# A change to a kernel

A Trainium2 kernel in raw Bass. Each change is traced through the code before it is run; then its result is given, and at the end why.

## The inputs

From the reference program:

~~~python
D_MODEL = 1024
BATCH = 1
SEQ = 512
DEPTH = 2
EPS = 1e-6
RWKV_HEADS = 8
RWKV_HEAD_DIM = 64
RWKV_DIM = RWKV_HEADS * RWKV_HEAD_DIM
DECAY_LORA = 64
AAA_LORA = 64
GATE_LORA = 160
RWKV_IN = 3 * RWKV_DIM + DECAY_LORA + AAA_LORA + GATE_LORA
GN_EPS = 64e-5
MLA_HEADS = 4
MLA_NOPE = 64
MLA_ROPE = 32
MLA_QK = MLA_NOPE + MLA_ROPE
MLA_V = 64
MLA_DIM = MLA_HEADS * MLA_V
Q_LORA = 192
KV_LORA = 128
MLA_IN = Q_LORA + KV_LORA + MLA_ROPE
ROPE_THETA = 10000.0
Q_BLOCK = 128
GMLP_GROUPS = 4
GMLP_GROUP_DIM = 64
GMLP_DIM = GMLP_GROUPS * GMLP_GROUP_DIM
CHUNK = 128
GMLP_IN = 2 * GMLP_DIM
N_IN = RWKV_IN + MLA_IN + GMLP_IN
D_MIX = RWKV_DIM + MLA_DIM + GMLP_DIM
MEM_TOKENS = 256
MEM_HEADS = 4
MEM_HEAD_DIM = 64
MEM_DIM = MEM_HEADS * MEM_HEAD_DIM
N_GROUPS = 4
EXPERTS_PER_GROUP = 8
N_EXPERTS = N_GROUPS * EXPERTS_PER_GROUP
TOP_K = 2
D_EXPERT = 512
MOE_BLOCK = 128
kernel_name = 'hybrid_rwkv7_mla_gmlp_memxattn_hmoe'
~~~

The reference program's inputs, by name, type and shape:

~~~text
x: float32 [1, 512, 1024]
mem: float32 [1, 256, 1024]
positions: int32 [1, 512]
norm_mix_g: float32 [2, 1024]
w_in: float32 [2, 1024, 2688]
shift_mu: float32 [2, 1824]
rwkv_w0: float32 [2, 512]
rwkv_w_up: float32 [2, 64, 512]
rwkv_a0: float32 [2, 512]
rwkv_a_up: float32 [2, 64, 512]
rwkv_g_up: float32 [2, 160, 512]
rwkv_k_k: float32 [2, 512]
rwkv_k_a: float32 [2, 512]
rwkv_r_k: float32 [2, 8, 64]
rwkv_ln_g: float32 [2, 512]
rwkv_ln_b: float32 [2, 512]
mla_q_norm_g: float32 [2, 192]
mla_w_uq: float32 [2, 192, 384]
mla_kv_norm_g: float32 [2, 128]
mla_w_ukv: float32 [2, 128, 512]
mla_q_g: float32 [2, 96]
mla_k_g: float32 [2, 96]
gmlp_v_norm_g: float32 [2, 256]
gmlp_ws: float32 [2, 4, 128, 128]
gmlp_b: float32 [2, 4, 128]
w_out: float32 [2, 1024, 1024]
mem_norm_g: float32 [1024]
mem_w_kv: float32 [1024, 512]
mem_k_g: float32 [64]
norm_mem_g: float32 [2, 1024]
mem_w_q: float32 [2, 1024, 256]
mem_q_g: float32 [2, 64]
mem_w_o: float32 [2, 256, 1024]
norm_ffn_g: float32 [2, 1024]
moe_w_group: float32 [2, 1024, 4]
moe_b_group: float32 [2, 4]
moe_w_expert: float32 [2, 1024, 32]
moe_b_expert: float32 [2, 32]
moe_w1: float32 [2, 32, 1024, 512]
moe_w3: float32 [2, 32, 1024, 512]
moe_w2: float32 [2, 32, 512, 1024]
~~~

## The kernel

This version passes the check below. Parts that the changes do not touch are left out, as marked.

~~~python
import numpy as np
import concourse.bass as bass
from concourse import mybir
from contextlib import ExitStack
F32 = mybir.dt.float32
I32 = mybir.dt.int32
ALU = mybir.AluOpType
ACT = mybir.ActivationFunctionType
AX = mybir.AxisListType.X
P = 128
DEPTH, SEQ, D = 2, 512, 1024
NT = SEQ // P
KD = D // P
MEM = 256
RC = 4
RH, RN = 8, 64
HEADS = 4
QK, NOPE, HALF = 96, 64, 16
# ... lines 19 to 21 left out
CAP = 64
EPS, GN_EPS = 1e-6, 64e-5
# ... lines 24 to 42 left out
class Chain:
    def __init__(self, sem):
        self.sem, self.n = sem, 0
    def on(self, eng):
        def step(ins):
            self.n += 1
            ins.then_inc(self.sem, 1)
            eng.wait_ge(self.sem, self.n)
        return step
def build(nc, xT_d, memT_d, pos_d, inv_d, colp_d, memcol_d, w_in_d, lora_d, gup_d, gup2_d, wuq_d, wukv_d, wsT_d,
          gb_d, w_out_d, wkv_d, wm_d, wr_d, br_d, we_d, out_d):
    ctx = ExitStack()
    with ctx:
        ys_d = nc.dram_tensor("expert_rows", (NE * CAP, D), F32, kind="Internal").ap()
        def sb(name, shape, dt=F32):
            return ctx.enter_context(nc.sbuf_tensor(name, shape, dt))
        stage = []
        held = [ExitStack()]
        def sem(name):
            stage.append(held[0].enter_context(nc.semaphore(name)))
            return stage[-1]
# ... lines 64 to 81 left out
        B = [ctx.enter_context(nc.psum_tensor(f"bank{i}", [P, 512], F32)) for i in range(8)]
        xT = sb("xT", [P, KD, SEQ])
        hT = sb("hT", [P, KD, SEQ])
        ring = sb("ring", [P, 6, 4096])
        arena = sb("arena", [P, 10880])
        ident = sb("ident", [P, P])
        ones_mean = sb("ones_mean", [P, P])
        ones = sb("ones", [P, P])
        head_sum = sb("head_sum", [P, P])
        head_mean = sb("head_mean", [P, P])
        before = sb("before", [P, P])
        mask4 = sb("mask4", [P, 4, P])
        causal = sb("causal", [P, P])
# ... lines 95 to 100 stand in the diff
        colp = sb("colp", [P, NCOL])
        half0 = sb("half0", [P, 12])
        lora_w = sb("lora_w", [P, 512])
        gup_w = sb("gup_w", [P, 512])
        gup2_w = sb("gup2_w", [32, 512])
        wuq = sb("wuq", [P, 2, HEADS * QK])
        wukv = sb("wukv", [P, 512])
        wr = sb("wr", [P, KD, NG + NE])
        brb = sb("brb", [P, NG + NE])
        memKT = sb("memKT", [P, 2, MEM])
        memV = sb("memV", [P, 2, MEM])
# ... lines 112 to 118 stand in the diff
        kT = arena[:, 2048:4096].rearrange("p (c t) -> p c t", c=RC)
        vT = arena[:, 4096:6144].rearrange("p (c t) -> p c t", c=RC)
        lora = arena[:, 6144:6656]
# ... lines 122 to 128 left out
        def ring_view(unit, first, n):
            return ring[:, unit, first:first + n]
        def fours(ap):
            return ap.rearrange("p (c t) -> p c t", c=RC)
# ... lines 133 to 138 left out
        s_gp = sem("pool_order")
# ... lines 140 to 147 left out
        vch, ach, gch = Chain(s_vc), Chain(s_ac), Chain(s_gp)
# ... lines 149 to 152 left out
        with nc.Block() as block:
            @block.sync
            def _(eng):
                eng.dma_start(xT[:, :, :], xT_d).then_inc(s_in, 16)
                eng.dma_start(memx, memT_d).then_inc(s_in, 16)
                eng.dma_start(memcol, memcol_d).then_inc(s_in, 16)
                eng.dma_start(wkv, wkv_d).then_inc(s_in, 16)
                eng.dma_start(smalli[:, 0:NT], pos_d).then_inc(s_in, 16)
                eng.dma_start(small[:, 0:HALF], inv_d).then_inc(s_in, 16)
                eng.wait_ge(s_in, 16 * 6)
            @block.gpsimd
            def _(eng):
                g = gch.on(eng)
                def fill(t, v):
                    g(eng.memset(t, v))
                def keep(t, pattern, base, cm, op, other):
                    g(eng.affine_select(out=t, in_=t, compare_op=op, fill=other, base=base, pattern=pattern,
                                        channel_multiplier=cm))
                fill(ident[:, :], 0.0)
                keep(ident[:, :], [[-1, P]], 0, 1, ALU.not_equal, 1.0)
                fill(ones[:, :], 1.0)
                fill(ones_mean[:, :], 1.0 / D)
                for t, v in ((head_sum, 1.0), (head_mean, 1.0 / RN)):
                    fill(t[:, :], 0.0)
                    fill(t[0:64, 0:64], v)
                    fill(t[64:128, 64:128], v)
                fill(before[:, :], 1.0)
                keep(before[:, :], [[1, P]], 0, -1, ALU.is_gt, 0.0)
                fill(mask4[:, :, :], 1.0)
# ... lines 182 to 185 left out
                fill(causal[:, :], 0.0)
                keep(causal[:, :], [[-1, P]], 0, 1, ALU.is_ge, -BIG)
                fill(pair1[:, :], 0.0)
                v = pair1[:, :].rearrange("p (a b) -> p a b", b=2)[:, :, 0]
                keep(v, [[-2, 64]], -1, 1, ALU.not_equal, 1.0)
                fill(lvl[:, :, :], 1.0)
                for L in range(6):
                    b = 2 << L
# ... lines 194 to 199 stand in the diff
                g(eng.iota(slot_iota[:, :], pattern=[[1, SEQ]], base=0, channel_multiplier=0,
                           allow_small_or_imprecise_dtypes=True))
                g(eng.iota(slot0[:, :], pattern=[[CAP, NE]], base=0, channel_multiplier=0,
                           allow_small_or_imprecise_dtypes=True))
                fill(epsc[:, 0:1], EPS)
                fill(epsc[:, 1:2], GN_EPS)
                fill(epsc[:, 2:3], 0.0)
                eng.sem_inc(s_gc, 1)
            @block.vector
            def _(eng):
                v = vch.on(eng)
                eng.wait_ge(s_in, 16 * 6)
                pf = small[:, 16:20]
                v(eng.tensor_copy(pf, smalli[:, 0:NT]))
                ang, kq, ang2 = small[:, 32:96], small[:, 96:160], small[:, 160:224]
                v(eng.tensor_tensor(ang.rearrange("p (i j) -> p i j", i=NT),
                                    pf.unsqueeze(2).to_broadcast([P, NT, HALF]),
                                    small[:, 0:HALF].unsqueeze(1).to_broadcast([P, NT, HALF]), ALU.mult))
# ... lines 218 to 230 left out
                eng.sem_inc(s_done, 1)
# ... lines 232 to 244 left out
            def _(eng):
# ... lines 246 to 254 left out
                eng.activation(small[:, 256:512], B[0][:, 0:MEM], ACT.Sqrt, bias=epsc[:, 0:1]).then_inc(s_mrt, 1)
# ... lines 256 to 265 left out
                eng.activation(krs[:, 1, :], B[5][:, 0:MEM], ACT.Sqrt, bias=epsc[:, 0:1]).then_inc(s_mrt, 1)
# ... lines 267 to 294 left out
        s_vc, s_ac, s_gp = layer_sem("dve_order_l"), layer_sem("act_order_l"), layer_sem("pool_order_l")
        vch, ach, gch = Chain(s_vc), Chain(s_ac), Chain(s_gp)
# ... lines 297 to 304 left out
        with nc.Fori(0, DEPTH) as layer:
# ... lines 306 to 328 left out
            def norm_root(eng, n0):
                eng.wait_ge(s_nm, n0 + 1)
                eng.activation(rs4, B[7][:, 0:NT], ACT.Sqrt, bias=epsc[:, 0:1]).then_inc(s_rt, 1)
# ... lines 332 to 337 left out
            def norm_scale(eng, n0, gain):
                eng.wait_ge(s_rt, n0 + 1)
                eng.reciprocal(rs4, rs4).then_inc(s_rr, 1)
                eng.wait_ge(s_rb, n0 + 1)
                for k in range(KD):
                    eng.scalar_tensor_tensor(out=hT[:, k, :], in0=xT[:, k, :], scalar=col(gain, k), in1=B[4][:, :],
                                             op0=ALU.mult, op1=ALU.mult).then_inc(s_h, 1)
# ... lines 345 to 350 stand in the diff
                                            ident[:, :], start=True, stop=True)
                return last
# ... lines 353 to 358 left out
            ring_flat = ring[:, :, :].rearrange("p u n -> p (u n)")
# ... lines 360 to 362 left out
            for c in range(RC):
                dest[c], dest[4 + c], dest[8 + c] = rT[:, c, :], kT[:, c, :], vT[:, c, :]
            NPAR = 7
            X4, X3 = [fours(ring_view(1, 2048 * z, 2048)) for z in range(2)]
            X1, X5 = [fours(ring_view(0, 2048 * z, 2048)) for z in range(2)]
            X2, X6 = [fours(ring_view(2, 2048 * z, 2048)) for z in range(2)]
            AT, bonus = [fours(ring_view(3, 2048 * z, 2048)) for z in range(2)]
            BT = fours(ring_view(5, 2048, 2048))
            kk_sq = BT
            mid = small[:, 0:16].rearrange("p (c n) -> p c n", c=RC)
            lastr = small[:, 16:32].rearrange("p (c n) -> p c n", c=RC)
            fexp = small[:, 32:44].rearrange("p (c n) -> p c n", c=RC)
            sg2 = small[0:32, 64:576]
            s_b1, s_b2, s_b3 = sem("kk_squared"), sem("kk_summed"), sem("kk_floored")
# ... lines 377 to 383 stand in the diff
            def flat(ap):
                return ap.rearrange("p c t -> p (c t)")
# ... lines 386 to 390 left out
            with nc.Block() as block:
                @block.sync
                def _(eng):
                    eng.dma_start(colp[:, :], colp_d[lay].rearrange("a p n -> p (a n)")).then_inc(s_col, 16)
                    for c in (3, 1, 0, 2, 4, 5):
                        c0, w = UNIT_AT[c], UNIT_W[c]
                        eng.dma_start(ins_flat[c], w_in_d[lay, :, KD * c0:KD * (c0 + w)].rearrange("a p n -> p (a n)")
                                      ).then_inc(s_win[c], 16)
                    eng.dma_start(lora_w[:, :], lora_d[lay].rearrange("a p n -> p (a n)")).then_inc(s_par, 16)
                    eng.dma_start(gup_w[:, :], gup_d[lay].rearrange("a p n -> p (a n)")).then_inc(s_par, 16)
                    eng.dma_start(gup2_w[:, :], gup2_d[lay].rearrange("a p n -> p (a n)")).then_inc(s_par, 16)
                    eng.dma_start(wuq[:, :, :], wuq_d[lay].rearrange("a p k n -> p (a k) n")).then_inc(s_par, 16)
                    eng.dma_start(wukv[:, :], wukv_d[lay].rearrange("a p n -> p (a n)")).then_inc(s_par, 16)
                    eng.dma_start(wr[:, :, :], wr_d[lay].rearrange("a p k n -> p (a k) n")).then_inc(s_par, 16)
                    eng.dma_start(brb[:, :], br_d[lay].broadcast_to([P, NG + NE])).then_inc(s_par, 16)
# ... lines 406 to 413 stand in the diff
                    def evict(n):
                        j = TILE_ORDER[n]
                        _, w, _, shifted = TILE[j]
                        eng.wait_ge(s_pj, n + 1)
                        if shifted:
# ... lines 419 to 421 left out
                            eng.activation(shp[:, m % 2, 1:SEQ + 1], B[n % 4][:, :], ACT.Copy).then_inc(s_pad, 1)
# ... lines 423 to 429 left out
                    eng.activation(half0[:, 0:8], colp[:, COLS["w0"]:COLS["w0"] + 8], ACT.Copy, scale=0.5)
                    eng.wait_ge(s_sh, 1)
                    a(eng.activation(lora[0:64, :], lora[0:64, :], ACT.Tanh))
                    eng.sem_inc(s_b5, 1)
                    for n in range(2, 6):
                        evict(n)
                    for c in range(RC):
                        eng.wait_ge(s_ap, c + 1)
                        eng.activation(X4[:, c, :], B[4 + c][:, :], ACT.Tanh, scale=0.5,
                                       bias=half0[:, 4 + c:5 + c]).then_inc(s_ta, 1)
                    evict(6)
                    for c in range(RC):
                        eng.wait_ge(s_wp, c + 1)
                        eng.activation(X3[:, c, :], B[4 + c][:, :], ACT.Tanh, scale=0.5,
                                       bias=half0[:, c:c + 1]).then_inc(s_th, 1)
                    for n in range(7, 10):
                        evict(n)
                    eng.wait_ge(s_b1, 4)
# ... lines 448 to 454 stand in the diff
                    eng.activation(flat(X6), flat(X6), ACT.Exp).then_inc(s_ex, 1)
                    eng.activation(flat(X3), flat(X5), ACT.Exp).then_inc(s_ex, 1)
                    eng.activation(fexp, fexp, ACT.Exp).then_inc(s_ex, 1)
                    evict(14)
                    eng.activation(flat(X2), flat(X5), ACT.Exp, scale=-1.0).then_inc(s_ex, 1)
                    evict(15)
                    eng.wait_ge(s_sh, 15)
                    eng.activation(gd, gd, ACT.Tanh, scale=0.5)
                    a(eng.activation(sg2, t14[0:32, :], ACT.Tanh, scale=0.5))
                    eng.sem_inc(s_b8, 1)
# ... lines 465 to 471 left out
                def _(eng):
                    v = vch.on(eng)
# ... lines 474 to 489 left out
                    eng.wait_ge(s_gp, 1)
# ... lines 491 to 499 left out
                    for c in range(RC):
                        eng.tensor_scalar(X1[:, c, :], kT[:, c, :], col("k_k", c), None, ALU.mult).then_inc(s_b1, 1)
                    for c in range(RC):
# ... lines 503 to 508 left out
                    v(eng.tensor_tensor(chunks(X5), chunks(X5),
                                        small[:, 0:16].unsqueeze(2).to_broadcast([P, 16, P]), ALU.subtract))
# ... lines 511 to 520 stand in the diff
                        last = eng.tensor_tensor(X1[:, c, :], X1[:, c, :], B[4 + c][:, :], ALU.mult)
                    last.then_inc(s_kn, 1)
                    shift(12)
# ... lines 524 to 530 left out
                    v(eng.scalar_tensor_tensor(out=flat(AT), in0=flat(X1), scalar=-1.0, in1=flat(X6),
                                               op0=ALU.mult, op1=ALU.mult))
                    v(eng.tensor_tensor(flat(X1), flat(X1), flat(X4), ALU.mult))
                    for c in range(RC):
# ... lines 535 to 538 left out
                    for c in range(RC):
# ... lines 540 to 549 left out
                    for c in range(RC):
                        eng.wait_ge(s_bs, 2 + c)
                        v(eng.tensor_tensor(bonus[:, c, :], B[4 + c][:, :], vT[:, c, :], ALU.mult))
                @block.tensor
                def _(eng):
                    def lora_a():
                        eng.wait_ge(s_par, 16 * NPAR)
                        eng.wait_ge(s_sh, 1)
                        for c in range(RC):
                            nc.tensor.matmul(B[4 + c][:, :], lora_w[64:128, c * P:(c + 1) * P], lora[64:128, :],
                                             start=True, stop=True).then_inc(s_ap, 1)
                    def lora_decay():
                        eng.wait_ge(s_b5, 1)
                        for c in range(RC):
                            eng.wait_ge(s_ta, c + 1)
                            nc.tensor.matmul(B[4 + c][:, :], lora_w[0:64, c * P:(c + 1) * P], lora[0:64, :], start=True,
                                             stop=True).then_inc(s_wp, 1)
# ... lines 567 to 583 stand in the diff
                            eng.wait_ge(s_bp, c + 1)
                            nc.tensor.matmul(B[4 + c][:, :], head_sum[:, :], X4[:, c, :], start=True,
                                             stop=True).then_inc(s_bs, 1)
                    norm_mean(eng, 0, nrm_acc)
                    norm_spread(eng, 0)
                    between = {5: lora_a, 6: lora_decay, 10: kk_sums, 11: kk_spread, NTILE + 1: bonus_sums}
# ... lines 590 to 612 left out
            big = [ring[:, n, :].rearrange("p (h m t) -> p h m t", h=RH, m=4) for n in range(2)]
            XL = [ring_view(2, 1024 * n, 1024).rearrange("p (h t) -> p h t", h=RH) for n in range(2)]
            XU = [ring_view(2, 2048 + 1024 * n, 1024).rearrange("p (h t) -> p h t", h=RH) for n in range(2)]
            h_flat = hT[:, :, :].rearrange("p k t -> p (k t)")
            Vt, Bt, Kt = [[h_flat[:, 512 * (3 * n + q):512 * (3 * n + q) + 512] for n in range(2)] for q in range(3)]
# ... lines 618 to 623 stand in the diff
            s_wbc = sem("tril_ak_v_copied")
            s_tr, s_tc = sem("chunk_transposed"), sem("chunk_copied")
            s_g4, s_gm = sem("products_done"), sem("products_masked")
# ... lines 627 to 637 left out
            def level_rows(L):
                return slice(0, 64) if L == 5 else slice(0, P)
            with nc.Block() as block:
                @block.tensor
                def _(eng):
                    def outputs(n):
                        s, tok = n % 2, slice(n * P, (n + 1) * P)
                        for c in range(RC):
# ... lines 646 to 649 left out
                            for m, Z in ((3, fours(Vt[s])), (2, fours(flat(Um)))):
                                for e in range(2):
                                    rows = slice(64 * e, 64 * e + 64)
# ... lines 653 to 656 left out
                    for n0 in (0, 2):
                        flips, turned, levels = 8 * (n0 // 2), 16 * (n0 // 2), 24 * (n0 // 2)
                        for s in range(2):
# ... lines 660 to 672 left out
                            for h in range(RH):
                                g = RH * n + h
                                rows = slice(64 * (h % 2), 64 * (h % 2) + 64)
                                if g >= 4:
                                    eng.wait_ge(s_gm, g - 3)
                                bank = B[2 + g % 4]
# ... lines 679 to 725 left out
                        for s in range(2):
# ... lines 727 to 737 left out
                            if n < NT - 1:
                                for h in range(RH):
                                    rows = slice(64 * (h % 2), 64 * (h % 2) + 64)
# ... lines 741 to 753 left out
                            if n < NT - 1:
                                for h in range(RH):
                                    rows = slice(64 * (h % 2), 64 * (h % 2) + 64)
# ... lines 757 to 762 left out
                def _(eng):
                    eng.memset(STb[0], 0.0).then_inc(s_bz, 1)
                    eng.memset(STb[1], 0.0).then_inc(s_bz, 1)
# ... lines 766 to 796 left out
                def _(eng):
                    v = vch.on(eng)
                    k = 0
                    for n0 in (0, 2):
# ... lines 801 to 836 left out
                        for s in range(2):
# ... lines 838 to 845 left out
                            kv, bu = [B[b][:, 0:256].rearrange("p (c t) -> p c t", c=RC) for b in (5, 3)]
                            if n:
                                v(eng.tensor_tensor(Stmp, kv, ST[:, :, :], ALU.add))
# ... lines 849 to 853 left out
                            for e in range(2):
                                rows = slice(64 * e, 64 * e + 64)
                                last = eng.tensor_tensor(STb[(n + 1) % 2][rows, :, 64 * e:64 * e + 64], Stmp[rows],
                                                         fexp[rows, :, n:n + 1].to_broadcast([64, RC, RN]), ALU.mult)
                            last.then_inc(s_stc, 1)
                            if n < NT - 2:
                                v(eng.tensor_tensor(ST[:, :, :], Stmp,
                                                    fexp[:, :, n:n + 1].to_broadcast([P, RC, RN]), ALU.mult))
# ... lines 862 to 895 stand in the diff
                    for c in range(RC):
                        eng.wait_ge(s_gn1, c + 1)
# ... lines 898 to 905 stand in the diff
                        v(eng.scalar_tensor_tensor(out=X2[:, c, :], in0=X2[:, c, :], scalar=col("ln_b", c),
                                                   in1=bonus[:, c, :], op0=ALU.add, op1=ALU.add))
                        eng.wait_ge(s_gg, c + 1)
                        v(eng.tensor_tensor(hT[:, c, :], X2[:, c, :], B[c][:, :], ALU.mult))
            end_stage()
            q_sb = ring_view(0, 0, 1536).rearrange("p (i h n) -> p i h n", i=NT, h=HEADS)
            k_sb = ring_view(0, 1536, 1536).rearrange("p (i h n) -> p i h n", i=NT, h=HEADS)
            v_sb = ring_view(0, 3072, 1024).rearrange("p (i n) -> p i n", i=NT)
            qT = ring_view(1, 0, 2048).rearrange("p (h t) -> p h t", h=HEADS)
            kTm = ring_view(1, 2048, 2048).rearrange("p (h t) -> p h t", h=HEADS)
            PT = [ring_view(2, 2048 * z, 2048).rearrange("p (j q) -> p j q", j=NT) for z in range(2)]
# ... lines 917 to 922 left out
            gsq = arena[:, 3840:4864].rearrange("p (i n) -> p i n", n=RN)
# ... lines 924 to 953 left out
            def mla_out(eng, h):
                rows = slice(64 * (h % 2), 64 * (h % 2) + 64)
                eng.wait_ge(s_pv, h + 1)
                eng.activation(hT[rows, 4 + h // 2, :], B[4 + h % 2][rows, :], ACT.Copy).then_inc(s_oc, 1)
# ... lines 958 to 971 left out
            def pv(eng, h):
                rows = slice(64 * (h % 2), 64 * (h % 2) + 64)
# ... lines 974 to 980 left out
            with nc.Block() as block:
                @block.sync
                def _(eng):
                    eng.dma_start(wsm, wsT_d[lay].rearrange("a p g n -> p (a g) n")).then_inc(s_gw, 16)
                    for half in range(2):
                        for c in range(2):
                            eng.dma_start(gbb[64 * half:64 * half + 64, c, :],
                                          gb_d[lay, 2 * c + half, :].broadcast_to([64, P])).then_inc(s_gb, 16)
                    for z in range(2):
                        eng.dma_start(ring[:, 3 + z, :], w_out_d[lay, :, 4096 * z:4096 * z + 4096].rearrange("a p n -> p (a n)")
                                      ).then_inc(s_wo[z], 16)
                    eng.dma_start(ring[:, 5, :], wm_d[lay].rearrange("a p n -> p (a n)")).then_inc(s_wm, 16)
                @block.gpsimd
                def _(eng):
                    g = gch.on(eng)
                    eng.memset(lat_w[:, 0:1], 1.0 / 192)
                    g(eng.memset(lat_w[:, 1:2], 1.0 / 192))
                    eng.memset(lat_w[0:32, 0:1], 0.0)
                    g(eng.memset(lat_w[:, 2:3], 1.0 / P))
                    eng.sem_inc(s_lw, 1)
                    eng.wait_ge(s_gw, 16)
                    eng.tensor_tensor(wsm, wsm, mask4[:, 2:3, :].to_broadcast([P, 4, P]),
                                      ALU.mult).then_inc(s_ws, 1)
                @block.scalar
                def _(eng):
# ... lines 1006 to 1010 left out
                    eng.activation(lat[:, 0:8], B[0][:, 0:8], ACT.Sqrt, bias=epsc[:, 0:1]).then_inc(s_l3, 1)
                    for i in range(NT):
                        eng.wait_ge(s_up, i + 1)
                        eng.wait_ge(s_l4, 1)
                        eng.activation(q_sb[:, i, :, :], B[1 + i][:, 0:384].rearrange("p (h n) -> p h n", h=HEADS),
                                       ACT.Copy, scale=lat[:, 2 * i:2 * i + 1]).then_inc(s_upc, 1)
                    for i in range(NT):
                        eng.wait_ge(s_up, 4 + i + 1)
                        src = B[(5 + i) % 8][:, :].rearrange("p (h n) -> p h n", h=HEADS)
                        eng.activation(k_sb[:, i, :, 0:NOPE], src[:, :, 0:NOPE], ACT.Copy,
                                       scale=lat[:, 2 * i + 1:2 * i + 2])
                        eng.activation(v_sb[:, i, :].rearrange("p (h n) -> p h n", h=HEADS), src[:, :, NOPE:P],
                                       ACT.Copy, scale=lat[:, 2 * i + 1:2 * i + 2]).then_inc(s_upc, 1)
# ... lines 1024 to 1026 left out
                    eng.activation(gsq, gv.rearrange("p i (g n) -> p (i g) n", n=RN), ACT.Square).then_inc(s_gq, 1)
                    for z, src in enumerate((q_sb, k_sb)):
# ... lines 1029 to 1031 left out
                        eng.activation(qk_sq, src.rearrange("p i h n -> p (i h) n"), ACT.Square).then_inc(s_r1, 1)
# ... lines 1033 to 1036 left out
                    eng.sem_inc(s_r3, 1)
                    for z in range(8):
                        eng.wait_ge(s_qt, z + 1)
                        dst = (qT if z < 4 else kTm)[0:QK, z % 4, :]
                        eng.activation(dst, B[z][0:QK, :], ACT.Copy,
                                       scale=col("q_g" if z < 4 else "k_g")[0:QK, :]).then_inc(s_qc, 1)
                    n = 0
                    for h in range(HEADS):
                        for i in range(NT):
# ... lines 1046 to 1049 left out
                            eng.activation(Pm[n % 2][:, 0:w], B[n % 2][:, 0:w], ACT.Exp, scale=SC,
                                           bias=mx[:, n:n + 1], accum_out=sm[:, n:n + 1]).then_inc(s_ex2, 1)
# ... lines 1052 to 1059 left out
                def _(eng):
# ... lines 1061 to 1069 left out
                    eng.reciprocal(lat[:, 0:8], lat[:, 0:8]).then_inc(s_l4, 1)
# ... lines 1071 to 1087 left out
                    eng.sem_inc(s_r0, 1)
                    eng.wait_ge(s_upc, 8)
                    eng.sem_inc(s_r0, 1)
                    eng.wait_ge(s_gq, 1)
                    v(eng.tensor_reduce(g_rs, gsq, AX, ALU.add))
                    eng.sem_inc(s_gs, 1)
                    for z in range(2):
                        eng.wait_ge(s_r1, z + 1)
                        v(eng.tensor_reduce(qk_rs[:, 16 * z:16 * z + 16], qk_sq, AX, ALU.add))
                        eng.sem_inc(s_r2, 1)
# ... lines 1098 to 1105 left out
                    eng.tensor_tensor(f, f, g_rs.unsqueeze(2).to_broadcast([P, 16, RN]), ALU.mult).then_inc(s_gn, 1)
# ... lines 1107 to 1127 left out
                def _(eng):
# ... lines 1129 to 1149 left out
                    for z in range(8):
                        eng.wait_ge(s_qn, z // 4 + 1)
                        src = (q_sb, k_sb)[z // 4]
# ... lines 1153 to 1200 left out
            SCX = float(RN) ** -0.5
# ... lines 1202 to 1221 left out
            def pv_x(eng, h):
                rows = slice(64 * (h % 2), 64 * (h % 2) + 64)
# ... lines 1224 to 1236 left out
            def out_x(eng, h):
                rows = slice(64 * (h % 2), 64 * (h % 2) + 64)
                eng.wait_ge(s_xv, h + 1)
                eng.activation(oX[rows, h // 2, :], B[6 + h % 2][rows, :], ACT.Copy).then_inc(s_xo, 1)
# ... lines 1241 to 1246 left out
            with nc.Block() as block:
                @block.sync
                def _(eng):
                    for j in range(3):
                        load_unit(eng, 0, j, 0, s_e[j])
                @block.tensor
                def _(eng):
# ... lines 1254 to 1284 left out
                    for h in range(HEADS):
                        rows = slice(64 * (h % 2), 64 * (h % 2) + 64)
# ... lines 1287 to 1309 left out
                def _(eng):
# ... lines 1311 to 1317 left out
                    eng.activation(xf, B[2][:, 0:16], ACT.Sqrt, bias=epsc[:, 0:1]).then_inc(s_q3, 1)
                    for h in range(HEADS):
# ... lines 1320 to 1322 left out
                        for i in range(NT):
                            n = 4 * h + i
                            eng.activation(Px[h % 2][:, i, :],
                                           B[2 * (h % 2) + i // 2][:, (i % 2) * MEM:(i % 2 + 1) * MEM], ACT.Exp,
                                           scale=SCX, bias=mxx[:, n:n + 1], accum_out=smx[:, n:n + 1]
# ... lines 1328 to 1337 left out
                def _(eng):
# ... lines 1339 to 1348 left out
                    for c in range(2):
                        if c == 0:
                            eng.wait_ge(s_q3, 1)
                            eng.reciprocal(xf, xf).then_inc(s_q5, 1)
# ... lines 1353 to 1411 left out
            with nc.Block() as block:
                @block.sync
                def _(eng):
                    for j in range(3):
                        load_unit(eng, 1, j, 1, s_e[3 + j])
# ... lines 1417 to 1446 left out
                def _(eng):
                    norm_root(eng, 2)
                    for z in range(2 * NT):
                        eng.wait_ge(s_ht, z + 1)
                        eng.activation(htok[:, z // 2, 512 * (z % 2):512 * (z % 2) + 512], B[3 + z % 4][:, :],
                                       ACT.Copy).then_inc(s_htc, 1)
                    eng.wait_ge(s_gd, 1)
                    eng.activation(eg, eg, ACT.Exp).then_inc(s_ge2, 1)
                    eng.wait_ge(s_ed, 1)
                    eng.activation(ratio, ratio, ACT.Exp).then_inc(s_ee, 1)
                @block.vector
                def _(eng):
# ... lines 1459 to 1472 left out
                    eng.sem_inc(s_gd, 1)
# ... lines 1474 to 1481 left out
                    eng.sem_inc(s_rt2, 1)
                    v(eng.tensor_tensor(ratio, m2, m1, ALU.subtract))
                    eng.sem_inc(s_ed, 1)
# ... lines 1485 to 1576 left out
            with nc.Block() as block:
                @block.sync
                def _(eng):
                    eng.sem_inc(s_yo[0], 32)
                    eng.sem_inc(s_yo[1], 32)
                    def turn(g, u, more):
                        z = u % 2
                        if more:
                            eng.wait_ge(s_ua, GE * g + (u + 1))
                            load_unit(eng, z, 0, GE * g + (u + 2), s_e[3 * z])
                            eng.wait_ge(s_mu, GE * g + (u + 1))
                            load_unit(eng, z, 1, GE * g + (u + 2), s_e[3 * z + 1])
                            eng.wait_ge(s_dn, GE * g + (u + 1))
                            load_unit(eng, z, 2, GE * g + (u + 2), s_e[3 * z + 2])
                        eng.wait_ge(s_ys, GE * g + (u + 3))
                        store_rows(eng, z, GE * g + u)
                    with eng.Fori(0, GROUPS - 1) as g:
                        for u in range(GE):
                            turn(g, u, True)
                    for u in range(GE):
                        turn(GROUPS - 1, u, u < GE - 2)
                    for z in range(2):
                        eng.wait_ge(s_yo[z], 32 * (NE // 2 + 1))
# ... lines 1600 to 1639 left out
                def _(eng):
                    def turn(g, u):
                        w = u % 2
                        eng.wait_ge(s_mu, GE * g + (u + 1))
                        eng.activation(hr[w], b_up[w][:, :], ACT.Copy).then_inc(s_hr, 1)
                        eng.wait_ge(s_th, GE * g + (u + 1))
                        eng.activation(sg[w], up_half(b_flip[w], 0), ACT.Silu).then_inc(s_sg, 1)
                    with eng.Fori(0, GROUPS) as g:
                        eng.activation(small[:, 628:629], epsc[:, 2:3], ACT.Silu)
                        for u in range(GE):
                            turn(g, u)
                @block.vector
                def _(eng):
                    eng.sem_inc(s_ys, 2)
# ... lines 1654 to 1683 left out
            with nc.If(n_more > 0):
                with nc.Fori(0, n_more) as j:
                    e = nc.values_load(smalli[0:1, bass.ds(16 + j, 1)], min_val=0, max_val=NE - 1)
                    b = nc.values_load(smalli[0:1, bass.ds(32 + j, 1)], min_val=1, max_val=SEQ // CAP - 1)
                    with nc.Block() as block:
                        @block.sync
                        def _(eng):
                            for j in range(3):
                                load_unit(eng, 0, j, e, o_sem["w"])
                            eng.wait_ge(o_sem["w"], 48)
                        @block.tensor
                        def _(eng):
                            eng.wait_ge(o_sem["sel"], 1)
                            pe_gather0().then_inc(o_sem["g"], 1)
                            eng.wait_ge(o_sem["xr"], 1)
                            pe_flip(B[2], xr0).then_inc(o_sem["tx"], 1)
                            eng.wait_ge(o_sem["w"], 48)
                            eng.wait_ge(o_sem["xg"], 1)
                            pe_up0().then_inc(o_sem["up"], 1)
                            eng.wait_ge(o_sem["hr"], 1)
                            pe_flip(B[4], hr[0]).then_inc(o_sem["th"], 1)
                            eng.wait_ge(o_sem["hid"], 1)
                            pe_down(0, B[5]).then_inc(o_sem["dn"], 1)
                            eng.wait_ge(o_sem["sp"], 1)
                            pe_flip(B[1], hr[1]).then_inc(o_sem["spt"], 1)
                            eng.wait_ge(o_sem["spc"], 1)
                            eng.wait_ge(o_sem["ys"], 1)
                            for k in range(KD):
                                rows = slice(CAP * (k // 4), CAP * (k // 4) + CAP)
                                nc.tensor.matmul(B[k][:, :], ysb[0][rows, (k % 4) * P:(k % 4 + 1) * P],
                                                 spread[rows, :], start=True,
                                                 stop=True).then_inc(o_sem["add"], 1)
                        @block.scalar
                        def _(eng):
                            eng.wait_ge(o_sem["g"], 1)
                            eng.activation(xr0, B[0][:, :], ACT.Copy).then_inc(o_sem["xr"], 1)
                            eng.wait_ge(o_sem["up"], 1)
                            eng.activation(hr[0], B[3][:, :], ACT.Copy).then_inc(o_sem["hr"], 1)
                            eng.wait_ge(o_sem["th"], 1)
                            eng.activation(sg[0], up_half(B[4], 0), ACT.Silu).then_inc(o_sem["sg"], 1)
                            eng.wait_ge(o_sem["spt"], 1)
                            eng.activation(spread, B[1][:, :], ACT.Copy).then_inc(o_sem["spc"], 1)
# ... lines 1726 to 1745 left out
                                eng.wait_ge(o_sem["add"], k + 1)
# ... lines 1747 to 1759 left out
                def _(eng):
                    for i in range(NT):
                        for k in range(2):
                            eng.indirect_dma_start(out=yg[k][i], out_offset=None, in_=ys_d,
                                                   in_offset=bass.IndirectOffsetOnAxis(ap=slots_i[k][:, i:i + 1],
                                                                                       axis=0)).then_inc(s_ygs[i], 16)
                @block.vector
                def _(eng):
                    v = vch.on(eng)
                    for i in range(NT):
                        eng.wait_ge(s_ygs[i], 32 * layer + 32)
                        v(eng.tensor_scalar(yg[0][i], yg[0][i], gate1[:, i:i + 1], None, ALU.mult))
                        eng.scalar_tensor_tensor(out=yg[0][i], in0=yg[1][i], scalar=gate2[:, i:i + 1], in1=yg[0][i],
                                                 op0=ALU.mult, op1=ALU.add).then_inc(s_cb, 1)
                        if i:
                            add_rows(eng, i - 1)
                    add_rows(eng, NT - 1)
                @block.tensor
                def _(eng):
                    for i in range(NT):
                        eng.wait_ge(s_cb, i + 1)
                        for half in range(2):
                            for k in range(4):
                                kk = 4 * half + k
                                last = nc.tensor.transpose(B[2 * i + half][:, k * P:(k + 1) * P],
                                                           yg[0][i][:, kk * P:(kk + 1) * P], ident[:, :])
                        last.then_inc(s_cf, 1)
# ... lines 1787 to 1791 left out
            def _(eng):
                eng.dma_start(out_d, xT[:, :, :]).then_inc(s_out, 16)
                eng.wait_ge(s_out, 16)
_F = np.float32
def pack(inputs):
# ... lines 1797 to 1822 left out
    def rows(a):
# ... lines 1824 to 1859 left out
~~~

## The check

Each version is built for the chip and then run in the instruction-level simulator with its race detector on. The run must end, and the outputs must be finite and agree with the reference within bounds. A version can fail by a data race, a semaphore race, a deadlock, NaN or inf, wrong values, a read of memory that it has not written, or a refusal by the build. The simulator fills memory that was never written with NaN and refuses most reads of bytes that still belong to an earlier tile.

## Change 1, to the kernel above

~~~diff
--- before.py
+++ after.py
@@ -95,6 +95,7 @@
         pair1 = sb("pair1", [P, P])
         lvl = sb("lvl", [P, 6, 64])
         scan_keep = sb("scan_keep", [P, SEQ])
+        head_pick = sb("head_pick", [P, RC, 32])
         slot_iota = sb("slot_iota", [P, SEQ])
         slot0 = sb("slot0", [P, NE])
         epsc = sb("epsc", [P, 3])
@@ -112,7 +113,6 @@
         cosT = sb("cosT", [P, NT, HALF])
         sinT = sb("sinT", [P, NT, HALF])
         shp = sb("shift_in", [P, 2, SEQ + 1])
-        ST = sb("ST", [P, RC, RN])
         small = sb("small", [P, 640])
         smalli = sb("smalli", [P, 64], I32)
         rT = arena[:, 0:2048].rearrange("p (c t) -> p c t", c=RC)
@@ -194,6 +194,10 @@
                     v = lvl[:, L, :].rearrange("p (a j) -> p a j", j=b)
                     keep(v, [[-2 * b, 64 // b], [0, b]], 0, 1, ALU.is_ge, 0.0)
                     keep(v, [[2 * b, 64 // b], [0, b]], b, -1, ALU.is_gt, 0.0)
+                fill(head_pick[:, :, :], 0.0)
+                for c in range(RC):
+                    for e in range(2):
+                        fill(head_pick[64 * e:64 * e + 64, c, 2 * c + e:2 * c + e + 1], 1.0)
                 fill(scan_keep[:, :], 1.0)
                 for n in range(NT):
                     fill(scan_keep[:, n * P:n * P + 1], 0.0)
@@ -345,6 +349,20 @@
             def head_sums(bank, j, src, weight):
                 return nc.tensor.matmul(bank[:, 2 * j:2 * j + 2], src, weight.rearrange("p (e n) -> p e n", e=2)
                                         [:, :, 0], start=True, stop=True)
+            head_give = ring[:, 5, 1536:2048].rearrange("p (c n) -> p c n", c=RC)
+            def heads_summed(bank, src):
+                for c in range(RC):
+                    for i in range(NT):
+                        last = nc.tensor.matmul(bank[32 * i:32 * i + 32, 0:P], head_pick[:, c, :],
+                                                src[:, c, i * P:(i + 1) * P], start=c == 0, stop=c == RC - 1)
+                return last
+            def heads_given(bank, c, src):
+                return nc.tensor.matmul(bank[:, :], head_give[:, c, :], src, start=True, stop=True)
+            def root_by_tile(eng, out, src):
+                for i in range(NT):
+                    rows = slice(32 * i, 32 * i + 32)
+                    last = eng.activation(out[rows, i * P:(i + 1) * P], src[rows, :], ACT.Sqrt)
+                return last
             def head_spread(out, src):
                 for e in range(2):
                     last = nc.tensor.matmul(out[RN * e:RN * (e + 1), :], src[:, e:e + 1].to_broadcast([P, RN]),
@@ -377,7 +395,8 @@
             s_b4, s_b5 = sem("kk_root"), sem("lora_tanh")
             s_b6, s_b7, s_b8 = sem("kk_factors"), sem("kk_factors_spread"), sem("gate_tanh")
             s_kn = sem("kk_normed")
-            hf = small[:, 576:608]
+            hf, kk_rs = ring[:, 5, 2048:2048 + P], ring[:, 5, 3072:3584]
+            s_hg, s_kz = sem("head_give_ready"), sem("kk_factors_zeroed")
             s_wp, s_ap, s_th, s_ta = sem("decay_lora"), sem("a_lora"), sem("decay_tanh"), sem("a_tanh")
             s_cr, s_ex, s_bp, s_bs, s_el = (sem("cum_ready"), sem("decay_exps"), sem("bonus_product"),
                                             sem("bonus_summed"), sem("elementwise_done"))
@@ -406,8 +425,16 @@
                     eng.wait_ge(s_par, 16 * NPAR)
                 @block.gpsimd
                 def _(eng):
-                    eng.memset(shp[:, :, 0:1], 0.0).then_inc(s_gp, 1)
-                    gch.n += 1
+                    g = gch.on(eng)
+                    g(eng.memset(shp[:, :, 0:1], 0.0))
+                    g(eng.memset(head_give[:, :, :], 0.0))
+                    for i in range(NT):
+                        v = head_give[:, :, :].rearrange("p c (e n) -> p c e n", e=2)
+                        g(eng.affine_select(out=v, in_=v, compare_op=ALU.not_equal, fill=1.0, base=-32 * i,
+                                            pattern=[[-2, RC], [-1, 2], [0, RN]], channel_multiplier=1))
+                    eng.sem_inc(s_hg, 1)
+                    eng.wait_ge(s_bs, 1)
+                    eng.memset(kk_rs, 0.0).then_inc(s_kz, 1)
                 @block.scalar
                 def _(eng):
                     a = ach.on(eng)
@@ -448,7 +475,8 @@
                     eng.activation(flat(kk_sq), flat(X1), ACT.Square).then_inc(s_b2, 1)
                     evict(10)
                     eng.wait_ge(s_b3, 1)
-                    eng.activation(hf, hf, ACT.Sqrt).then_inc(s_b4, 1)
+                    eng.wait_ge(s_kz, 1)
+                    root_by_tile(eng, kk_rs, hf).then_inc(s_b4, 1)
                     for n in range(11, 14):
                         evict(n)
                     eng.wait_ge(s_cr, 1)
@@ -511,10 +539,9 @@
                     v(eng.tensor_copy(lastr, cum[:, :, :, P - 1]))
                     v(eng.tensor_tensor(fexp, lastr[:, :, 0:3], mid[:, :, 1:4], ALU.add))
                     eng.wait_ge(s_bs, 1)
-                    eng.tensor_scalar(hf, B[4][:, 0:32], 1e-24, None, ALU.max).then_inc(s_b3, 1)
+                    v(eng.tensor_scalar(hf, B[4][:, 0:P], 1e-24, None, ALU.max))
+                    eng.reciprocal(hf, hf).then_inc(s_b3, 1)
                     shift(10)
-                    eng.wait_ge(s_b4, 1)
-                    eng.reciprocal(hf, hf).then_inc(s_b6, 1)
                     shift(11)
                     for c in range(RC):
                         eng.wait_ge(s_b7, c + 1)
@@ -567,17 +594,12 @@
                     def kk_sums():
                         eng.wait_ge(s_b2, 1)
                         eng.wait_ge(s_th, 4)
+                        heads_summed(B[4], kk_sq).then_inc(s_bs, 1)
+                    def kk_spread():
+                        eng.wait_ge(s_hg, 1)
+                        eng.wait_ge(s_b4, 1)
                         for c in range(RC):
-                            for i in range(NT):
-                                last = head_sums(B[4], 4 * c + i, kk_sq[:, c, i * P:(i + 1) * P], head_sum)
-                        last.then_inc(s_bs, 1)
-                    def kk_spread():
-                        eng.wait_ge(s_b6, 1)
-                        for c in range(RC):
-                            for i in range(NT):
-                                j = 2 * (4 * c + i)
-                                last = head_spread(B[4 + c][:, i * P:(i + 1) * P], hf[:, j:j + 2])
-                            last.then_inc(s_b7, 1)
+                            heads_given(B[4 + c], c, kk_rs).then_inc(s_b7, 1)
                     def bonus_sums():
                         eng.wait_ge(s_kn, 1)
                         for c in range(RC):
@@ -618,6 +640,7 @@
             T1 = [ring_view(4, 1280 + 1024 * n, 1024).rearrange("p (h t) -> p h t", h=RH) for n in range(2)]
             Wm = [ap.rearrange("p (h t) -> p h t", h=RH) for ap in (ring_view(4, 0, 512), h_flat[:, 3584:4096])]
             Um = ring_view(4, 512, 512).rearrange("p (h t) -> p h t", h=RH)
+            ST = ring_view(5, 0, 256).rearrange("p (c t) -> p c t", c=RC)
             Stmp = ring_view(4, 1024, 256).rearrange("p (c t) -> p c t", c=RC)
             STb = [ap.rearrange("p (c t) -> p c t", c=RC) for ap in (ring_view(4, 3328, 512), h_flat[:, 3072:3584])]
             s_bz, s_wb, s_kv = sem("state_blocks_zeroed"), sem("tril_ak_v"), sem("state_kv")
@@ -862,34 +885,35 @@
             s_gn1, s_gn2, s_gn3, s_gn4 = sem("gn_mean"), sem("gn_centred"), sem("gn_squared"), sem("gn_var")
             s_gn5, s_gn6, s_gg = sem("gn_root"), sem("gn_factors"), sem("gate_done")
             s_gn7 = sem("gn_factors_spread")
+            s_gz = sem("gn_factors_zeroed")
+            gn_var, gn_rs = ring_view(1, 0, P), ring_view(1, 512, 512)
             with nc.Block() as block:
+                @block.gpsimd
+                def _(eng):
+                    eng.memset(gn_rs, 0.0).then_inc(s_gz, 1)
                 @block.tensor
                 def _(eng):
                     for c in range(RC):
                         nc.tensor.matmul(B[c][:, :], head_mean[:, :], rT[:, c, :], start=True,
                                          stop=True).then_inc(s_gn1, 1)
+                    eng.wait_ge(s_gn3, RC)
+                    heads_summed(B[4], X1).then_inc(s_gn4, 1)
                     for c in range(RC):
-                        eng.wait_ge(s_gn3, c + 1)
-                        for i in range(NT):
-                            last = head_sums(B[4], 4 * c + i, X1[:, c, i * P:(i + 1) * P], head_mean)
-                    last.then_inc(s_gn4, 1)
-                    eng.wait_ge(s_gn6, 1)
-                    for c in range(RC):
-                        for i in range(NT):
-                            j = 2 * (4 * c + i)
-                            last = head_spread(B[4 + c][:, i * P:(i + 1) * P], hf[:, j:j + 2])
-                        last.then_inc(s_gn7, 1)
                         nc.tensor.matmul(B[c][:, :], gup_w[:, c * P:(c + 1) * P], gd, start=True, stop=False)
                         nc.tensor.matmul(B[c][:, :], gup2_w[:, c * P:(c + 1) * P], sg2, start=False,
                                          stop=True).then_inc(s_gg, 1)
+                    eng.wait_ge(s_gn5, 1)
+                    for c in range(RC):
+                        heads_given(B[4 + c], c, gn_rs).then_inc(s_gn7, 1)
                 @block.scalar
                 def _(eng):
                     for c in range(RC):
                         eng.wait_ge(s_gn2, c + 1)
                         eng.activation(X1[:, c, :], rT[:, c, :], ACT.Square).then_inc(s_gn3, 1)
                     eng.activation(small[:, 628:629], epsc[:, 0:1], ACT.Sqrt)
-                    eng.wait_ge(s_gn4, 1)
-                    eng.activation(hf, B[4][:, 0:32], ACT.Sqrt, bias=epsc[:, 1:2]).then_inc(s_gn5, 1)
+                    eng.wait_ge(s_gz, 1)
+                    eng.wait_ge(s_gn6, 1)
+                    root_by_tile(eng, gn_rs, gn_var).then_inc(s_gn5, 1)
                 @block.vector
                 def _(eng):
                     v = vch.on(eng)
@@ -898,8 +922,9 @@
                         eng.tensor_tensor(rT[:, c, :], rT[:, c, :], B[c][:, :], ALU.subtract).then_inc(s_gn2, 1)
                     for c in range(RC):
                         if c == 0:
-                            eng.wait_ge(s_gn5, 1)
-                            eng.reciprocal(hf, hf).then_inc(s_gn6, 1)
+                            eng.wait_ge(s_gn4, 1)
+                            v(eng.tensor_scalar(gn_var, B[4][:, 0:P], 1.0 / RN, GN_EPS, ALU.mult, ALU.add))
+                            eng.reciprocal(gn_var, gn_var).then_inc(s_gn6, 1)
                         eng.wait_ge(s_gn7, c + 1)
                         v(eng.scalar_tensor_tensor(out=X2[:, c, :], in0=rT[:, c, :], scalar=col("ln_g", c),
                                                    in1=B[4 + c][:, :], op0=ALU.mult, op1=ALU.mult))
~~~

### Trace

1. Hunks in order.
 - `head_pick` [P,4,32] is added, global `ST` [P,4,64] is removed.
 - Setup Pool block: zero and eight fills of `head_pick`.
 - Helpers: `head_give` (ring unit 5, 1536:2048), `heads_summed`, `heads_given`, `root_by_tile`.
 - `hf` becomes ring 5 2048:2176, `kk_rs` ring 5 3072:3584; new `s_hg`, `s_kz`.
 - Layer Pool block: chained memset of `shp`, build of `head_give`, memset of `kk_rs`.
 - ACT: four roots. DVE: reciprocal before the root, the `s_b4` wait gone. PE: `kk_sums` and `kk_spread` rewritten, `s_b6` unused.
 - `ST` becomes ring 5 0:256.
 - Group norm: `gn_var` ring 1 0:128, `gn_rs` ring 1 512:1024, `s_gz`, rewritten waits.

2. Space: `head_pick` takes 128*4 = 512 bytes per partition, `ST` gave back 256*4 = 1024. The total shrinks. Three semaphores are added; the full count cannot be formed, and they are held per stage.

3. Sum arithmetic. `fill(head_pick[64 * e:64 * e + 64, c, 2 * c + e:2 * c + e + 1], 1.0)`: c=0,e=0 sets rows 0-63, column 0; c=1,e=1 sets rows 64-127, column 3; c=3,e=1 sets rows 64-127, column 7. Columns 8-31 stay 0. In `heads_summed`, lhsT is [128,32] and rhs [128,128], so the output is [32,128] at rows 32i. Row 32i+2c+e receives one nonzero contribution, from chunk c. All 128 partitions and columns 0:128 of B[4] are written.

4. Are four open groups in one bank destructive? The order is c=0 with i=0..3 all `start=True`, then c=1..3 accumulating. The Trainium skill (PSUM) says a first matmul clears bits over the bank times the quadrants written, and groups in different quadrants are independent. Output starts 0, 32, 64, 96 with M=32 touch one quadrant each. Different column tiles may also share a bank; all use K=128, so no distinct row tiles arise. Start 96 is among the positions the tensor-engine page lists. Closed.

5. Spread arithmetic. The `affine_select` value is p - 32i - 2c - e; where it is zero, 1.0 is filled. For i=0, row 0 feeds c=0,e=0; for i=2, row 67 feeds c=1,e=1; for i=3, row 103 feeds c=3,e=1. Earlier i fills survive since `not_equal` keeps the rest. The pattern has three dims matching [4,2,64]. `kk_rs` is zero outside the blocks rows 32i..32i+31, columns 128i..128i+127. So output row 64e+m at token t is `kk_rs[32*(t//128)+2c+e, t]`: the right head and token.

6. Can unused rows make NaN? Rows 8-31 of each quadrant hold sum 0, floor 1e-24, reciprocal 1e24, root 1e12, times a zero of `head_give`: 0. In group norm they hold 1/6.4e-4. Finite. The root of the reciprocal equals the reciprocal of the root, so the factors are unchanged.

7. `hf` and `kk_rs` lie inside `BT`, which is also `kk_sq` (2048:4096). Is `kk_sq` still being read? `heads_summed(B[4], kk_sq).then_inc(s_bs, 1)` sits on the last of sixteen matmuls; matmuls complete in program order. DVE waits `s_bs` 1 before writing `hf`, and Pool executes `eng.wait_ge(s_bs, 1)` before the memset. Later `s_bs` increments come from `bonus_sums`, behind `s_kn`, so value 1 can only mean the sums. `BT`'s own write is in left-out lines; the printed order puts the elementwise products after `s_b7` reached 4, when PE has finished reading `kk_rs`.

8. First-block chain. `v(eng.tensor_scalar(hf, ...))` waits for itself, then the reciprocal raises `s_b3`. ACT waits `s_b3` and `s_kz`, so zeroing precedes the roots. `root_by_tile` increments on the fourth activation only. The Trainium skill calls ScalarE strict FIFO, but the tensor-engine page's in-order-completion statement is about matmuls; for ACT the completion of the first three is a question. They run one [32,128] shape each on one in-order pipeline, and the PSUM page says engine-attached updates fire on completion; the fourth cannot pass the others in a FIFO. Closed on that.

9. PE: `kk_spread` waits `s_hg` 1 and `s_b4` 1. B[4] was read by DVE before `s_b3`, which precedes `s_b4`. B[5..7] were read by the decay tanh before `s_th` reached 4, waited on in `kk_sums`. DVE's removed `s_b4` wait guarded the reciprocal that moved up; `X1` still waits `s_b7`.

10. Deadlock? ACT's Square raises `s_b2` before `evict(10)`. `s_kz` needs `s_bs`, which `s_b3` already needed. PE at slot 11 waits `s_b4`, whose old counterpart `s_b6` came after `s_b4`, so it waits for less. Pool's `s_hg` depends on nothing but its own chain. No cycle.

11. `s_gp`: the layer chain formerly counted 1 by hand; now `g` makes the `shp` memset increment 1, with five more behind waits. DVE's `eng.wait_ge(s_gp, 1)` can be met only after increment 1, since the second instruction is held until then. Pool's memset followed by selects across cores is also waited on. Later `lat_w` counts continue from `gch.n`.

12. Does `head_give` at ring 5 1536:2048 collide? Input weights take 8*2720 = 21760 columns of the ring; if packed flat, they end at unit 5 column 1280. The tables and several scratch views are left out, so this rests on the total. Printed ring 5 users in the chunk stage are `ST` 0:256 and `BT` from 2048. The next overwrite, `ring[:, 5, :]` by the `wm_d` load, is in a later block than the group norm. Each layer rebuilds `head_give`.

13. `ST` in ring 5: n=0 skips the read (`if n`) and writes it under `n < NT - 2`; n=1 reads and rewrites; n=2 reads what n=1 wrote. No read precedes a write, and the input weights were consumed in an earlier block. Both uses are chained on DVE.

14. Group norm. PE waits `s_gn3` 4; that implies ACT saw `s_gn2` 4, so DVE finished reading B[0..3] before `gup` overwrites them. `heads_summed` raises `s_gn4`; DVE forms sum/64 + GN_EPS from B[4], one PSUM input, chained, then reciprocal raises `s_gn6`. ACT waits `s_gz` and `s_gn6`, roots, `s_gn5`; PE then overwrites B[4], already read. `gn_var` and `gn_rs` sit in the old `X4`/`big[1]` space, disjoint from `X1` (unit 0), `X2` (unit 2) and `bonus` (unit 3). The moved `gup` matmuls no longer wait for the factors and need none. Order has no cycle.

15. Legality: Pool touches only SBUF; the ACT roots take 32-row slices at partition starts 0, 32, 64, 96; matmul outputs are fp32 and at most 512 columns.

16. Weighing: no printed line gives a fault. The riskiest access is `kk_rs` and `hf` laid over `kk_sq`; `eng.wait_ge(s_bs, 1)` closes it. The residual doubt is hidden users of ring 5 below 2048. The forecast is a pass.

Verdict before the run: it passes the check (chance of passing: 80 in 100).

### Result

The version passed the check.

## Why change 1 passed

A near version failed with a data race:

~~~text
PsumBankConflict: PSUM bank conflict (core 0): PE WRITE(bank4) and the earlier PE WRITE(bank4) both use PSUM bank 4, partitions 0-31, and nothing orders them: the earlier instruction is PE instruction #171 and engine PE is only synchronized with PE instructions through #162. PSUM collision: two Tensor Engine matmuls from different row tiles (stationary operands at SBUF partitions 0 and 32, tiling mode 32x128) write the same PSUM bank quadrant (partitions 0-127 and 0-127) without ordering. The PE array runs different row tiles of one tiling mode concurrently; on trn2 this is NRT error 1004 (PSUM_COLLISION) at 4 or more fp32 columns per matmul and silently wrong sums at 1-2 columns.
[cut]
~~~

From that version to this one (the hunks that bear on the fault; 4 others are left out):

~~~diff
--- before.py
+++ after.py
@@ -358,7 +358,9 @@
                 return last
             def heads_given(bank, c, src):
+                return nc.tensor.matmul(bank[:, :], head_give[:, c, :], src, start=True, stop=True)
+            def root_by_tile(eng, out, src):
                 for i in range(NT):
-                    last = nc.tensor.matmul(bank[:, i * P:(i + 1) * P], head_give[32 * i:32 * i + 32, c, :],
-                                            src[32 * i:32 * i + 32, :], start=True, stop=True)
+                    rows = slice(32 * i, 32 * i + 32)
+                    last = eng.activation(out[rows, i * P:(i + 1) * P], src[rows, :], ACT.Sqrt)
                 return last
             def head_spread(out, src):
@@ -394,6 +396,6 @@
             s_b6, s_b7, s_b8 = sem("kk_factors"), sem("kk_factors_spread"), sem("gate_tanh")
             s_kn = sem("kk_normed")
-            hf = ring[:, 5, 2048:2048 + P]
-            s_hg = sem("head_give_ready")
+            hf, kk_rs = ring[:, 5, 2048:2048 + P], ring[:, 5, 3072:3584]
+            s_hg, s_kz = sem("head_give_ready"), sem("kk_factors_zeroed")
             s_wp, s_ap, s_th, s_ta = sem("decay_lora"), sem("a_lora"), sem("decay_tanh"), sem("a_tanh")
             s_cr, s_ex, s_bp, s_bs, s_el = (sem("cum_ready"), sem("decay_exps"), sem("bonus_product"),
@@ -432,4 +434,6 @@
                                             pattern=[[-2, RC], [-1, 2], [0, RN]], channel_multiplier=1))
                     eng.sem_inc(s_hg, 1)
+                    eng.wait_ge(s_bs, 1)
+                    eng.memset(kk_rs, 0.0).then_inc(s_kz, 1)
                 @block.scalar
                 def _(eng):
@@ -472,5 +476,6 @@
                     evict(10)
                     eng.wait_ge(s_b3, 1)
-                    eng.activation(hf, hf, ACT.Sqrt).then_inc(s_b4, 1)
+                    eng.wait_ge(s_kz, 1)
+                    root_by_tile(eng, kk_rs, hf).then_inc(s_b4, 1)
                     for n in range(11, 14):
                         evict(n)
@@ -882,6 +886,10 @@
             s_gn5, s_gn6, s_gg = sem("gn_root"), sem("gn_factors"), sem("gate_done")
             s_gn7 = sem("gn_factors_spread")
-            gn_rs = ring_view(1, 0, P)
+            s_gz = sem("gn_factors_zeroed")
+            gn_var, gn_rs = ring_view(1, 0, P), ring_view(1, 512, 512)
             with nc.Block() as block:
+                @block.gpsimd
+                def _(eng):
+                    eng.memset(gn_rs, 0.0).then_inc(s_gz, 1)
                 @block.tensor
                 def _(eng):
@@ -904,6 +912,7 @@
                         eng.activation(X1[:, c, :], rT[:, c, :], ACT.Square).then_inc(s_gn3, 1)
                     eng.activation(small[:, 628:629], epsc[:, 0:1], ACT.Sqrt)
-                    eng.wait_ge(s_gn4, 1)
-                    eng.activation(gn_rs, B[4][:, 0:P], ACT.Sqrt, scale=1.0 / RN, bias=epsc[:, 1:2]).then_inc(s_gn5, 1)
+                    eng.wait_ge(s_gz, 1)
+                    eng.wait_ge(s_gn6, 1)
+                    root_by_tile(eng, gn_rs, gn_var).then_inc(s_gn5, 1)
                 @block.vector
                 def _(eng):
~~~

`heads_given` was the place most likely to break. For each tile i, the eight per-head factors sit in rows 32i to 32i+7 of the slice 32i to 32i+31, and every output token needs only its own tile's rows.

The near version therefore contracted each 32-row slice alone. Four K=32 matmuls used `head_give[32 * i:32 * i + 32, c, :]` and wrote `bank[:, i * P:(i + 1) * P]`. Their stationary operands start at partitions 0, 32, 64 and 96. These are four row tiles, each writing 128 columns over all four quadrants of one bank.

The message names that: tiles at "partitions 0 and 32, tiling mode 32x128", bank 4. The pair is likely i=0 and i=1 of the first call, on `B[4]`. Disjoint columns do not help.

The rule is in the message and in the Trainium skill (PSUM page): different row tiles may not write one bank at the same time. The page measures error 1004 at four or more columns.

Here one matmul, `head_give[:, c, :], src, start=True, stop=True`, has K=128, so one row tile fills the bank. It is correct only because `src` is zero off the diagonal blocks. `eng.memset(kk_rs, 0.0)` and `eng.memset(gn_rs, 0.0)` zero it, the `s_kz` and `s_gz` waits order that before `root_by_tile`, and the roots fill the blocks. A chip run of either version: not run.

The trace in hindsight. The outcome was reached, but the decisive risk was only partly met. Step 5 showed that zero blocks give each token its own factor. Step 4 raised row tiles, "all use K=128", only for `heads_summed`; no step asked it of `heads_given`, and step 16 ranked the `kk_rs` overlay riskiest instead.

One reason in the trace is false: step 10 says the wait on `s_b4` "waits for less" than the old one on `s_b6`. The new `s_b4` follows the same floor, reciprocal and root, and also the Pool zeroing behind `s_kz`, and `s_hg` is a further new wait; only `shift(10)` dropped out of the path. Its conclusion still holds, since `s_kz` needs only the Pool chain and `s_bs`, and `s_hg` needs only the Pool chain.

Step 12 ("if packed flat") guessed at left-out tables, step 7 left the `BT` write to unseen lines, step 13 left the n=3 trip unsaid, and step 2's "held per stage" depends partly on unseen code. The pass settles the doubt over ring 5 below 2048 for the simulator only.

To carry over. When a change contracts partition slices of fewer than 128 rows, list each matmul's stationary start partition, tiling mode and output bank and quadrant: different row tiles of one tiling mode that write the same PSUM bank quadrant need ordering, or a separate bank or quadrant, even with disjoint columns. If a K=128 matmul over padded rows replaces them, check that the padding is zeroed, and that the zeroing is waited on, before the blocks are filled.
